# A change to a kernel

A Trainium2 kernel in raw Bass. Each change is traced through the code before it is run; then its result is given, and at the end why.

## The inputs

From the reference program:

~~~python
D_MODEL = 1024
BATCH = 1
SEQ = 2048
DEPTH = 2
GRID_W = 64
CTX_LEN = 256
HEAD_DIM = 64
N_Q_HEADS = 12
N_KV_HEADS = 4
Q_PER_KV = N_Q_HEADS // N_KV_HEADS
ATTN_W = N_Q_HEADS * HEAD_DIM
KV_W = N_KV_HEADS * HEAD_DIM
ROPE_THETA = 10000.0
ROPE_PAIRS = HEAD_DIM // 4
Q_BLOCK = 128
N_FGROUPS = 4
FGROUP_W = 64
FNET_W = N_FGROUPS * FGROUP_W
EVEN_MIX_W = ATTN_W + FNET_W
EVEN_IN_W = 2 * ATTN_W + 2 * KV_W + 2 * FNET_W
EVEN_SPLITS = [ATTN_W, 2 * ATTN_W, 2 * ATTN_W + KV_W, 2 * ATTN_W + 2 * KV_W, 2 * ATTN_W + 2 * KV_W + FNET_W]
MLSTM_HEADS = 4
MLSTM_HEAD_DIM = 256
MLSTM_W = MLSTM_HEADS * MLSTM_HEAD_DIM
CHUNK = 128
N_GATES = 4 * MLSTM_HEADS
ODD_IN_W = 5 * MLSTM_W + N_GATES
ODD_SPLITS = [MLSTM_W, 2 * MLSTM_W, 3 * MLSTM_W, 4 * MLSTM_W, 5 * MLSTM_W]
N_EVEN = (DEPTH + 1) // 2
N_ODD = DEPTH // 2
ALPHA = (2.0 * DEPTH) ** 0.25
BETA = (8.0 * DEPTH) ** -0.25
EPS = 1e-6
kernel_name = 'hybrid_gqa_fnet_mlstm_prefix_dit'
_drawn_inputs = setup_inputs
def setup_inputs(seed: int = 0) -> dict:
    key = jax.random.key(seed)
    ks = jax.random.split(key, 17)
    nrm = lambda k, shape, std: jax.random.normal(k, shape, jnp.float32) * std
    lin = jnp.linspace(3.0, 6.0, MLSTM_HEADS, dtype=jnp.float32)
    zer = jnp.zeros((MLSTM_HEADS,), jnp.float32)
    gate_base = jnp.concatenate([zer, lin, zer, lin])
    return {
        'x': nrm(ks[0], (BATCH, SEQ, D_MODEL), 1.0),
        'c': nrm(ks[1], (BATCH, D_MODEL), 1.0),
        'ctx': nrm(ks[2], (BATCH, CTX_LEN, D_MODEL), 1.0),
        'c_ctx': nrm(ks[3], (D_MODEL,), 1.0),
        'ada_w': nrm(ks[4], (DEPTH, D_MODEL, 3 * D_MODEL), 0.5 * D_MODEL ** -0.5),
        'ada_b': nrm(ks[5], (DEPTH, 3 * D_MODEL), 0.02),
        'post_ln_gain': 1.0 + nrm(ks[6], (DEPTH, D_MODEL), 0.02),
        'post_ln_bias': nrm(ks[7], (DEPTH, D_MODEL), 0.02),
        'even_w_in': nrm(ks[8], (N_EVEN, D_MODEL, EVEN_IN_W), D_MODEL ** -0.5),
        'even_q_gain': 1.0 + nrm(ks[9], (N_EVEN, HEAD_DIM), 0.02),
        'even_k_gain': 1.0 + nrm(ks[10], (N_EVEN, HEAD_DIM), 0.02),
        'even_f_gain': 1.0 + nrm(ks[11], (N_EVEN, N_FGROUPS, FGROUP_W), 0.02),
        'even_w_fmix': nrm(ks[12], (N_EVEN, N_FGROUPS, FGROUP_W, FGROUP_W), FGROUP_W ** -0.5),
        'even_w_out': nrm(ks[13], (N_EVEN, EVEN_MIX_W, D_MODEL), BETA * EVEN_MIX_W ** -0.5),
        'odd_w_in': nrm(ks[14], (N_ODD, D_MODEL, ODD_IN_W), D_MODEL ** -0.5),
        'odd_gate_bias': gate_base + nrm(ks[15], (N_ODD, N_GATES), 0.1),
        'odd_w_out': nrm(ks[16], (N_ODD, MLSTM_W, D_MODEL), BETA * MLSTM_W ** -0.5),
    }
def setup_inputs(seed=0):
    import zlib
    import numpy as np
    out = dict(_drawn_inputs(seed))
    spreads = {}
    factors = {'even_q_gain': 8.0, 'even_k_gain': 8.0, 'even_f_gain': 21.807}
    for name, (base, spread) in spreads.items():
        noise = np.random.default_rng([zlib.crc32(name.encode()), seed]).standard_normal(out[name].shape)
        drawn = base * np.exp(spread * noise) if base else spread * noise
        out[name] = __import__('jax').numpy.asarray(drawn.astype(out[name].dtype))
    for name, factor in factors.items():
        out[name] = (out[name] * factor).astype(out[name].dtype)
    return out
~~~

## The kernel

This version passes the check below. Parts that the changes do not touch are left out, as marked.

~~~python
from contextlib import ExitStack
import numpy as np
import concourse.bass as bass
from concourse import mybir
F32 = mybir.dt.float32
F32R = mybir.dt.float32r
ALU = mybir.AluOpType
ACT = mybir.ActivationFunctionType
AX = mybir.AxisListType
P = 128
D = 1024
KD = D // P
SEQ, CTX = 2048, 256
T = SEQ + CTX
NT = T // P
# ... lines 16 to 19 left out
NQ, NKV = 12, 4
# ... lines 21 to 25 left out
CH = 512
# ... lines 27 to 33 left out
VW = HD
class Memory:
# ... lines 36 to 39 left out
    def ps(self, name, shape=(P, 512)):
        return self.stack.enter_context(self.nc.psum_tensor(name, list(shape), F32))
# ... lines 42 to 64 left out
def modulation(nc, m, a, s, keep):
# ... lines 66 to 73 left out
    pcol = m.ps("mod_pcol")
    prow = [m.ps(f"mod_prow{i}") for i in range(2)]
# ... lines 76 to 92 left out
    with nc.Block() as block:
# ... lines 94 to 135 left out
        def _(pe):
            pe.wait_ge(rows_done, 2)
            nr = 0
            for n in range(2 * NCH):
                l, c = n // NCH, n % NCH
                pe.wait_ge(w_ld[n % 2], 16 * (n // 2 + 1))
                if c < 4:
                    if l == 1 and c == 0:
                        pe.wait_ge(col_done, 1)
                    for j in range(4):
                        t = 4 * c + j
                        for k in range(KD):
                            mm = nc.tensor.matmul(pcol[:, 2 * t:2 * t + 2], wbuf[:, n % 2, k, j * P:(j + 1) * P], sil[:, k, :],
                                                  start=(k == 0), stop=(k == KD - 1))
                    mm.then_inc(col_mm, 1)
                else:
                    for src in range(2 - l):
                        if nr >= 2:
                            pe.wait_ge(row_done, nr - 1)
                        for k in range(KD):
                            mm = nc.tensor.matmul(prow[nr % 2][:], sil_row[:, src, k, :], wbuf[:, n % 2, k, :], start=(k == 0), stop=(k == KD - 1))
                        mm.then_inc(row_mm, 1)
# ... lines 158 to 163 left out
def projections(nc, m, a, s, keep, layer):
# ... lines 165 to 168 left out
    GATED = (3, 6)[layer]
    NAR = CH if L0 else CH // 2
# ... lines 171 to 174 left out
    K, RING, NST, NACC, PIECES, NX = len(steps), 2, 3, 3, 2, 3
# ... lines 176 to 183 left out
    x = m.sb(tag + "x", [P, NX, D])
    stats, mv, rstd = m.sb(tag + "stats", [P, 2, 2, 6]), m.sb(tag + "mv", [P, 2, 2]), m.sb(tag + "rstd", [P, 2, 1])
    half, eps, warm = m.sb(tag + "half", [P, 1]), m.sb(tag + "eps", [P, 1]), m.sb(tag + "warm", [P, 1])
    tp = [m.ps(tag + f"tp{i}", (P, 2, 512)) for i in range(2)]
    acc = [m.ps(tag + f"acc{i}") for i in range(NACC)]
    if not L0:
# ... lines 190 to 192 left out
        gacc = m.ps(tag + "gacc")
# ... lines 194 to 198 left out
    x_ld, stats_done, var_done, rstd_done, xn_done = m.sem(tag + "x_ld", NX), m.sem(tag + "stats_d"), m.sem(tag + "var"), m.sem(tag + "rstd_d"), m.sem(tag + "xn")
    ready, tr_done, hf_dve, hf_act = m.sem(tag + "ready"), m.sem(tag + "tr"), m.sem(tag + "hf_dve"), m.sem(tag + "hf_act")
    w_ld, w_hi, w_lo = m.sem(tag + "w_ld"), m.sem(tag + "w_hi"), m.sem(tag + "w_lo")
    hi_done, lo_done, mm_done = m.sem(tag + "hi"), m.sem(tag + "lo"), m.sem(tag + "mm")
# ... lines 203 to 218 left out
    with nc.Block() as block:
        @block.sync
        def _(sp):
            def load_x(n):
                if n >= NX:
                    sp.wait_ge(tr_done, n - NX + 1)
                sp.dma_start(x[:, n % NX, :], x_src[n * P:(n + 1) * P, :]).then_inc(x_ld[n % NX], 16)
            for n in range(NX):
                load_x(n)
            for k, (c, t) in enumerate(steps):
                if c == 0 and t == 0:
                    load_x(NX)
# ... lines 231 to 236 left out
                at, width = (c * CH, CH) if L0 or c < GATED else (GATED * CH + (c - GATED) * NAR, NAR)
                sp.dma_start(out[t * P:(t + 1) * P, at:at + width], stage[:, k % NST, 0:width]).then_inc(stored[k % NST], 16)
# ... lines 239 to 244 left out
        def _(act):
# ... lines 246 to 297 left out
            for k, (c, t) in enumerate(steps):
# ... lines 299 to 303 left out
                if by_act[k]:
# ... lines 305 to 307 left out
                    nc.scalar.activation(stage[:, k % NST, :], acc[k % NACC][:], ACT.Silu if c else ACT.Copy).then_inc(out_act, 1)
# ... lines 309 to 313 left out
                elif c >= GATED:
                    act.wait_ge(mm_done, k + 1)
                    evicted(act, k - 1)
                    nc.scalar.activation(sg[:], acc[k % NACC][:], ACT.Sigmoid).then_inc(sg_done, 1)
# ... lines 318 to 353 left out
        def _(dve):
            V = nc.vector
            def statistics(n):
                p = n % 2
                dve.wait_ge(x_ld[n % NX], 16 * (n // NX) + 16)
                if n >= 2:
                    dve.wait_ge(rstd_done, n - 1)
                for h in range(2):
                    V.bn_stats(stats[:, p, h, :], x[:, n % NX, h * 512:(h + 1) * 512]).then_inc(stats_done, 1)
# ... lines 363 to 366 left out
            def normalise(n):
                p = n % 2
                dve.wait_ge(rstd_done, n + 1)
                V.tensor_scalar(x[:, n % NX, :], x[:, n % NX, :], mv[:, p, 0:1], rstd[:, p, :], ALU.subtract, ALU.mult).then_inc(xn_done, 1)
# ... lines 371 to 383 left out
            def out_of_psum(k):
# ... lines 385 to 391 left out
                if c < GATED:
                    V.tensor_copy(st, acc[k % NACC][:]).then_inc(out_done, 1)
                else:
                    i = k - first_of[GATED]
                    dve.wait_ge(sg_done, i + 1)
                    V.tensor_tensor(st[:, NAR:], acc[k % NACC][:, NAR:], sg[:, NAR:], ALU.mult).then_inc(sgz_done, 1)
# ... lines 398 to 422 left out
        def _(pe):
            def turned(n):
# ... lines 425 to 428 left out
                for k in range(KD):
                    tr = nc.tensor.transpose(tp[n % 2][:, k // 4, (k % 4) * P:(k % 4 + 1) * P], x[:, n % NX, k * P:(k + 1) * P], keep["ident"][:])
# ... lines 431 to 433 left out
            for k, (c, t) in enumerate(steps):
# ... lines 435 to 440 left out
                for i in range(KD):
                    if k == first_of[c] and i % KP == 0:
                        piece_low(pe, PIECES * c + i // KP)
                    mm = split_mm(nc, acc[k % NACC][:], h_hi[:, r, i, :], h_lo[:, r, i, :], whi[:, c % 2, i, :], wlo[:, c % 2, i, :], i == 0, i == KD - 1)
                mm.then_inc(mm_done, 1)
                if not L0 and c == 0:
# ... lines 447 to 450 left out
                    for i in range(KD):
                        mm = split_mm(nc, gacc[:, 0:P], wg_hi[:, i, :], wg_lo[:, i, :], h_hi[:, r, i, :], h_lo[:, r, i, :], i == 0, i == KD - 1)
                    mm.then_inc(g_mm, 1)
# ... lines 454 to 457 left out
def over_turns(eng, count, before, body, after=None):
# ... lines 459 to 473 left out
def heads(nc, m, a, s, keep, kres, vres):
    NHD, NU, NR_RAW = NQ + NKV, FW // HD, 3
    NS = NHD + NU
# ... lines 477 to 480 left out
    sq = m.sb("hd_sq", [P, NS, HD])
    ss, root, near, rs = m.sb("hd_ss", [P, NS]), m.sb("hd_root", [P, NS]), m.sb("hd_near", [P, NS]), m.sb("hd_rs", [P, 2, NS])
# ... lines 483 to 491 left out
    tp = [m.ps(f"hd_tp{i}") for i in range(NGR)]
# ... lines 493 to 500 left out
    with nc.Block() as block:
# ... lines 502 to 524 left out
        def _(act):
# ... lines 526 to 539 left out
            def out_of_psum(n):
                p = n % 2
                for g in range(NGR):
# ... lines 543 to 546 left out
                    dst = qt[:, p, 4 * g:4 * g + 4, :] if g < 3 else kres[:, 4 * (g - 3):4 * (g - 3) + 4, n * P:(n + 1) * P]
# ... lines 548 to 569 left out
        def _(pool):
# ... lines 571 to 580 left out
            for n in range(NT):
# ... lines 582 to 586 left out
                for i, (lo, hi) in enumerate(SPLIT):
                    x2 = raw[:, n % NR_RAW, lo * HD:hi * HD].rearrange("p (h d) -> p h d", d=HD)[:, :, 32:64]
                    nc.gpsimd.tensor_tensor(px2[:, :, lo:hi, :], x2.unsqueeze(1).broadcast_to([P, 2, hi - lo, 32]),
                                            table[:, p, :, 2 * i + 1, :].unsqueeze(2).broadcast_to([P, 2, hi - lo, 32]), ALU.mult).then_inc(px2_done, 1)
# ... lines 591 to 609 left out
        def _(dve):
# ... lines 611 to 618 left out
            V.tensor_scalar(gf[:], gf[:], 2.0 * float(HD) ** 0.5, None, ALU.mult).then_inc(g_done, 1)
            def low_part(n):
                p = n % 2
                dve.wait_ge(hi_done, 2 * n + 2)
                V.tensor_tensor(parts[:, p, 0:NQ, HD:P], rot[:, p, 0:NQ, :], parts[:, p, 0:NQ, 0:HD].bitcast(F32), ALU.subtract).then_inc(lo_done, 1)
                V.tensor_tensor(parts[:, p, NHD:, 0:HD], rot[:, p, NQ:NHD, :], parts[:, p, NQ:NHD, 0:HD].bitcast(F32), ALU.subtract).then_inc(lo_done, 1)
            for n in range(NT):
                p = n % 2
                dve.wait_ge(table_done, n + 1)
                if n:
                    dve.wait_ge(r1_done, n)
                    dve.wait_ge(r2_done, n)
                for i, (lo, hi) in enumerate(SPLIT):
                    x1 = raw[:, n % NR_RAW, lo * HD:hi * HD].rearrange("p (h d) -> p h d", d=HD)[:, :, 0:32]
                    V.tensor_tensor(px1[:, :, lo:hi, :], x1.unsqueeze(1).broadcast_to([P, 2, hi - lo, 32]),
                                    table[:, p, :, 2 * i, :].unsqueeze(2).broadcast_to([P, 2, hi - lo, 32]), ALU.mult).then_inc(px1_done, 1)
                dve.wait_ge(sq_done, 2 * n + 2)
                if n:
                    dve.wait_ge(root_done, n)
                    dve.wait_ge(near_done, 3 * n)
                V.tensor_reduce(ss[:], sq[:], AX.X, ALU.add).then_inc(ss_done, 1)
                if n:
                    low_part(n - 1)
                dve.wait_ge(root_done, n + 1)
                if n >= 2:
                    dve.wait_ge(rot_done, n - 1)
                    dve.wait_ge(un_half, n - 1)
                V.reciprocal(near[:], root[:]).then_inc(near_done, 1)
                dve.wait_ge(near_done, 3 * n + 1)
                V.scalar_tensor_tensor(near[:], ss[:], HD * EPS, near[:], ALU.add, ALU.mult).then_inc(near_done, 1)
                dve.wait_ge(near_done, 3 * n + 2)
                V.tensor_tensor(near[:], near[:], root[:], ALU.add).then_inc(near_done, 1)
                dve.wait_ge(near_done, 3 * n + 3)
                V.reciprocal(rs[:, p], near[:]).then_inc(rs_done, 1)
                dve.wait_ge(px1_done, 2 * n + 2)
                dve.wait_ge(px2_done, 2 * n + 2)
                if n:
                    dve.wait_ge(rot_done, n)
                V.tensor_tensor(turn[:, :, 0:32], px1[:, 0], px2[:, 1], ALU.subtract).then_inc(r1_done, 1)
                dve.wait_ge(r1_done, n + 1)
                dve.wait_ge(r2_done, n + 1)
                dve.wait_ge(rs_done, n + 1)
                if n >= 2:
                    dve.wait_ge(lo_done, 2 * n - 2)
                V.tensor_tensor(rot[:, p], turn[:], rs[:, p, 0:NHD].unsqueeze(2).broadcast_to([P, NHD, HD]), ALU.mult).then_inc(rot_done, 1)
            low_part(NT - 1)
        @block.tensor
        def _(pe):
            pe.wait_ge(fixed_done, 3)
            for n in range(NT):
                p = n % 2
                pe.wait_ge(lo_done, 2 * n + 2)
                for g in range(NGR):
                    if n:
                        pe.wait_ge(tr_out[g], n)
                    for i in range(4):
                        tr = nc.tensor.transpose(tp[g][:, i * P:(i + 1) * P], parts[:, p, 4 * g + i, :].bitcast(F32), keep["ident"][:])
                    tr.then_inc(tr_done[g], 1)
def attention(nc, m, a, s, keep, kres, vres, tag, q0, nq, nb, nk):
    W = nq * P
    NP, NB = nk // 2, QPK * nb
    LAT = NP > 1
    TOTAL = NKV * NB
    RING, QB = 6, 2 if LAT else TOTAL
    U = 3 if LAT else 1
    C = NP // U
    spans = [(x, min(512, nk * P - x)) for x in range(0, nk * P, 512)]
    NS = len(spans)
    NX = nq * NS
    AHEAD = (2, 2, 2, 2, 2, 2, 2, 2, 0) if LAT else (0,)
    EXTRA = 2
    IN_DVE, IN_POOL = (0, 1, 3), (2, 5, 4, 6, 7, 8)
    qa, qb = m.sb(tag + "qa", [P, QB, W], F32R), m.sb(tag + "qb", [P, QB, W], F32R)
    qx = m.sb(tag + "qx", [P, QB, W], F32R) if LAT else qa
    e = m.sb(tag + "e", [P, RING, 2, W])
    mx = m.sb(tag + "mx", [P, NX])
    negm = m.sb(tag + "negm", [P, QB, nq], F32R)
    acc_d, acc_p = m.sb(tag + "acc_d", [P, 2, W]), m.sb(tag + "acc_p", [P, 2, W])
    asum, ot = m.sb(tag + "asum", [P, 2, W]), m.sb(tag + "ot", [P, 2, W])
    rden = m.sb(tag + "rden", [P, nq])
# ... lines 699 to 706 stand in the diff
    st_mm, e_done, pv_mm = m.sem(tag + "st_mm"), m.sem(tag + "e"), m.sem(tag + "pv_mm")
    add_d, add_p, comb_done, asum_done = (m.sem(tag + x) for x in ("add_d", "add_p", "comb", "asum"))
    ot_done, fold_mm, rden_done, o_done = (m.sem(tag + x) for x in ("ot", "fold_mm", "rden", "o"))
    stored = m.sem(tag + "stored", 2)
    fixed = lambda n: isinstance(n, int)
    def over_blocks(eng, body):
        if not LAT:
            for n in range(TOTAL):
                body(n // NB, n, n, n, (n + 1) // NB)
            return
        V = NB // 2
        for g in range(NKV):
            lead = 2 if g == 0 else 1
            for x in range(2 * lead):
                body(g, NB * g + x, x % 2, V * g + x // 2, g)
            with eng.Fori(lead, V - 1) as v:
                for p in range(2):
                    body(g, v * 2 + (NB * g + p), p, v + V * g, g)
            for p in range(2):
                n = NB * g + NB - 2 + p
                body(g, n, p, n // 2, g + p if n < TOTAL - 1 else None)
    use = lambda n, v: (v if LAT else 0)
    pair = lambda p, j: (NP * p + j) % RING
    prev_p = lambda p, back: (p - back) % 2 if LAT else p - back
    with nc.Block() as block:
        @block.sync
        def _(sp):
            sp.dma_start(fold[:], a["fold"]).then_inc(fold_ld, 16)
            def load_x(n, p):
                h = n // nb
                cols = bass.ds((q0 + (n % nb) * nq) * P, W)
                sp.dma_start(qx[:, p, :].bitcast(F32), s["q"][bass.ds(h, 1), :, cols].rearrange("h p n -> p (h n)")).then_inc(x_ld[p], 16)
            def load(n, p):
                h = n // nb
                cols = bass.ds((q0 + (n % nb) * nq) * P, W)
                sp.dma_start(qa[:, p, :].bitcast(F32), s["q"][bass.ds(h, 1), :, cols].rearrange("h p n -> p (h n)")).then_inc(q_ld[p], 16)
                sp.dma_start(qb[0:HD, p, :].bitcast(F32), s["q"][bass.ds(h, 1), 0:HD, cols].rearrange("h p n -> p (h n)")).then_inc(q_ld[p], 16)
            def row(n, p):
                sp.wait_ge(negm_done, n + 1)
                if fixed(n) and n == 0:
                    sp.wait_ge(zero_done, 1)
                for i in range(nq):
                    sp.dma_start(qb[HD:HD + 1, p, i * P:(i + 1) * P].bitcast(F32), negm[:, p, i:i + 1].bitcast(F32)).then_inc(row_ld[p], 16)
            def store(n, p):
                sp.wait_ge(o_done, n + 1)
                h = n // nb
                rows = bass.ds((q0 + (n % nb) * nq) * P, W)
                sp.dma_start(s["attn"][rows, bass.ds(h * HD, HD)].rearrange("(t p) d -> p t d", p=P), o[:, p % 2]).then_inc(stored[p % 2], 16)
            for n in range(QB):
                if LAT:
                    load_x(n, n)
                load(n, n)
            row(0, 0)
            if not LAT:
                for n in range(1, TOTAL):
                    row(n, n)
            def body(g, n, p, v, nxt):
                more = LAT and not (fixed(n) and n + 2 >= TOTAL)
                if more:
                    sp.wait_ge(sx_mm, (n + 1) * NX)
                    load_x(n + 2, p)
                if LAT and nxt is not None:
                    row(n + 1, 1 - p)
                if not (fixed(n) and n == 0):
                    store(n - 1, prev_p(p, 1))
                if more:
                    sp.wait_ge(st_mm, (n + 1) * NP)
                    load(n + 2, p)
            over_blocks(sp, body)
            store(TOTAL - 1, TOTAL - 1)
            for i in range(2):
                sp.wait_ge(stored[i], 16 * (TOTAL // 2))
        @block.scalar
        def _(act):
            def weights(n, p, j):
                k = n * NP + j
                act.wait_ge(st_mm, k + 1)
                if not (fixed(k) and k < RING):
                    act.wait_ge(pv_mm, k - RING + 1)
                    if not LAT:
                        act.wait_ge(asum_done, k - RING + 1)
                    else:
                        old, b = (j - RING, n) if j >= RING else (j + NP - RING, n - 1)
                        if old in IN_DVE:
                            act.wait_ge(add_d, b * 2 + max(IN_DVE.index(old), 1))
                        else:
                            act.wait_ge(add_p, b * 5 + max(IN_POOL.index(old), 1))
                nc.scalar.activation(e[:, pair(p, j), :, :], st[(NP * p + j) % 2][:, :, 0:W], ACT.Exp).then_inc(e_done, 1)
            def out(n, p):
                act.wait_ge(pv_mm, (n + 1) * NP)
                if not (fixed(n) and n < 2):
                    act.wait_ge(fold_mm, n - 1)
                nc.scalar.activation(ot[:, p % 2, :], acc[:, 0:W], ACT.Copy).then_inc(ot_done, 1)
            def body(g, n, p, v, nxt):
                if not (fixed(n) and n == 0):
                    out(n - 1, prev_p(p, 1))
                for j in range(NP):
                    weights(n, p, j)
            over_blocks(act, body)
            out(TOTAL - 1, TOTAL - 1)
        @block.gpsimd
        def _(pool):
            nc.gpsimd.memset(ones[:], 1.0).then_inc(ones_done, 1)
            def sums(n, p):
                pool.wait_ge(e_done, n * NP + 6)
                if not (fixed(n) and n == 0):
                    pool.wait_ge(asum_done, n)
                nc.gpsimd.tensor_tensor(acc_p[:], e[:, pair(p, 2)], e[:, pair(p, 5)], ALU.add).then_inc(add_p, 1)
                for i, j in enumerate(IN_POOL[2:]):
                    pool.wait_ge(e_done, n * NP + j + 1)
                    pool.wait_ge(add_p, n * 5 + i + 1)
                    nc.gpsimd.tensor_tensor(acc_p[:], acc_p[:], e[:, pair(p, j)], ALU.add).then_inc(add_p, 1)
                pool.wait_ge(add_d, n * 2 + 2)
                pool.wait_ge(add_p, n * 5 + 5)
                nc.gpsimd.tensor_tensor(acc_p[:], acc_p[:], acc_d[:], ALU.add).then_inc(comb_done, 1)
                pool.wait_ge(comb_done, n + 1)
                if not (fixed(n) and n < 2):
                    pool.wait_ge(fold_mm, n - 1)
                nc.gpsimd.tensor_tensor(asum[:, p % 2, :], acc_p[:, 0, :], acc_p[:, 1, :], ALU.add).then_inc(asum_done, 1)
            def body(g, n, p, v, nxt):
                if LAT:
                    sums(n, p)
            if LAT:
                over_blocks(pool, body)
        @block.vector
        def _(dve):
            V = nc.vector
            V.memset(qb[HD:P].bitcast(F32), 0.0).then_inc(zero_done, 1)
            def maxima(n, p, x):
# ... lines 836 to 842 stand in the diff
                    dve.wait_ge(row_ld[p], v * (16 * nq))
                V.tensor_reduce(negm[:, p, :], mx[:].rearrange("p (s c) -> p s c", s=nq), AX.X, ALU.max, negate=True).then_inc(negm_done, 1)
            def add(n, p, i):
                dve.wait_ge(e_done, n * NP + IN_DVE[i + 1] + 1)
                if i == 0:
                    if not (fixed(n) and n == 0):
                        dve.wait_ge(comb_done, n)
                    V.tensor_tensor(acc_d[:], e[:, pair(p, 0)], e[:, pair(p, 1)], ALU.add).then_inc(add_d, 1)
                else:
                    dve.wait_ge(add_d, n * 2 + i)
                    V.tensor_tensor(acc_d[:], acc_d[:], e[:, pair(p, IN_DVE[i + 1])], ALU.add).then_inc(add_d, 1)
            def norm(n, p, v):
                dve.wait_ge(fold_mm, n + 1)
                V.reciprocal(rden[:], fo[:, 0:nq * (HD + 1)].rearrange("p (s d) -> p s d", s=nq)[:, :, HD]).then_inc(rden_done, 1)
                dve.wait_ge(rden_done, n + 1)
                if not (fixed(n) and n < 2):
                    dve.wait_ge(stored[p % 2], v * 16)
                V.tensor_tensor(o[:, p % 2], fo[:, 0:nq * (HD + 1)].rearrange("p (s d) -> p s d", s=nq)[:, :, 0:HD],
                                rden[:].unsqueeze(2).broadcast_to([P, nq, HD]), ALU.mult).then_inc(o_done, 1)
            def body(g, n, p, v, nxt):
                started = not (fixed(n) and n == 0)
                if not LAT:
                    dve.wait_ge(e_done, n + 1)
                    if n >= 2:
                        dve.wait_ge(fold_mm, n - 1)
                    V.tensor_tensor(asum[:, p % 2, :], e[:, pair(p, 0), 0, :], e[:, pair(p, 0), 1, :], ALU.add).then_inc(asum_done, 1)
                    if started:
                        norm(n - 1, p - 1, (n - 1) // 2)
                    return
                x = 0
                def some(count):
                    nonlocal x
                    if nxt is not None:
                        for i in range(x, x + count):
                            maxima(n + 1, 1 - p, i)
                        x += count
                for j in range(NP):
                    if j and j % C == 0:
                        some(EXTRA)
                        add(n, p, j // C - 1)
                    some(AHEAD[j])
                    if j == 7 and nxt is not None:
                        bias(n + 1, 1 - p, v + p)
                    if j == 8 and started:
                        norm(n - 1, 1 - p, v - 1 + p)
            for n in range(1 if LAT else TOTAL):
                for x in range(NX):
                    maxima(n, n, x)
                bias(n, n, 0)
            over_blocks(dve, body)
            norm(TOTAL - 1, TOTAL - 1, (TOTAL - 1) // 2)
        @block.tensor
        def _(pe):
            mm = nc.tensor.matmul
# ... lines 897 to 907 stand in the diff
                    pe.wait_ge(q_ld[p], (v + 1) * 32 if LAT else 32)
                    pe.wait_ge(row_ld[p], (v + 1) * (16 * nq) if LAT else 16 * nq)
                if not (fixed(k) and k < 2):
                    pe.wait_ge(e_done, k - 1)
                dst = st[(NP * p + j) % 2]
                for t in range(2):
                    keys = slice((2 * j + t) * P, (2 * j + t + 1) * P)
                    mm(dst[:, t, 0:W], kres[:, g, keys], qa[:, p, :], start=True, stop=False)
                    y = mm(dst[:, t, 0:W], kres[:, NKV + g, keys], qb[:, p, :], start=False, stop=True)
                y.then_inc(st_mm, 1)
            def values(g, n, p, j):
                pe.wait_ge(e_done, n * NP + j + 1)
                if j == 0 and not (fixed(n) and n == 0):
                    pe.wait_ge(ot_done, n)
                for t in range(2):
                    y = mm(acc[t * HD:(t + 1) * HD, 0:W], vres[:, 2 * j + t, g, :], e[:, pair(p, j), t, :], start=(j == 0), stop=(j == NP - 1))
                y.then_inc(pv_mm, 1)
            def folded(n, p):
                pe.wait_ge(ot_done, n + 1)
# ... lines 927 to 932 stand in the diff
                    y = mm(fo[:, at + HD:at + HD + 1], asum[:, p % 2, cols], ones[:], start=True, stop=True)
                y.then_inc(fold_mm, 1)
            def body(g, n, p, v, nxt):
                started = not (fixed(n) and n == 0)
                last_g = (n - 1) // NB if fixed(n) else g
                if not LAT:
                    scores(g, n, p, 0, 0)
                    if started:
                        values(last_g, n - 1, p - 1, 0)
                    if n >= 2:
                        folded(n - 2, p - 2)
                    return
                x = 0
                def some(count):
                    nonlocal x
                    if nxt is not None:
                        for i in range(x, x + count):
                            high_scores(n + 1, 1 - p, v + p, nxt, i)
                        x += count
                for j in range(NP):
                    if j == 0 and started:
                        for i in range(NP - C, NP):
                            values(last_g, n - 1, 1 - p, i)
                    if j and j % C == 0:
                        some(EXTRA)
                        for i in range(j - C, j):
                            values(g, n, p, i)
                    some(AHEAD[j])
                    scores(g, n, p, v, j)
                    if j == 7 and started:
                        folded(n - 1, 1 - p)
            pe.wait_ge(fold_ld, 16)
            pe.wait_ge(ones_done, 1)
            for n in range(1 if LAT else TOTAL):
                for x in range(NX):
                    high_scores(n, n, 0, n // NB, x)
            over_blocks(pe, body)
            n = TOTAL - 1
            if LAT:
                for j in range(NP - C, NP):
                    values(NKV - 1, n, 1, j)
                folded(n, 1)
            else:
                values(NKV - 1, n, n, 0)
                folded(n - 1, n - 1)
                folded(n, n)
class OutWeights:
    def __init__(self, nc, m, layer, w):
        tag = f"ow{layer}_"
        self.nc, self.w, self.tag = nc, w, tag
        self.whi, self.wlo = m.sb(tag + "whi", [P, KD, D], F32R), m.sb(tag + "wlo", [P, KD, D], F32R)
        self.wst = m.sb(tag + "wst", [P, D])
    def signals(self, m):
        self.ld, self.hi, self.lo = (m.sem(self.tag + x) for x in ("ld", "hi", "lo"))
    def load(self, eng, k):
        eng.wait_ge(self.lo, k)
        eng.dma_start(self.wst[:], self.w[bass.ds(k * P, P), :]).then_inc(self.ld, 16)
    def high_part(self, act, k):
        act.wait_ge(self.ld, k * 16 + 16)
        self.nc.scalar.activation(self.whi[:, k, :], self.wst[:], ACT.Copy).then_inc(self.hi, 1)
    def low_part(self, pool, k):
        pool.wait_ge(self.hi, k + 1)
        self.nc.gpsimd.tensor_tensor(self.wlo[:, k, :], self.wst[:], self.whi[:, k, :].bitcast(F32), ALU.subtract).then_inc(self.lo, 1)
def fourier(nc, m, a, s, keep, out_weights):
    jobs = ((0, CT, "dft_ctx"), (CT, LT, "dft_lat"))
    H = LT // 2
    u = m.sb("fo_u", [P, NT, FW])
    ev, od = m.sb("fo_ev", [P, H - 1, FW]), m.sb("fo_od", [P, H - 1, FW])
    z = m.sb("fo_z", [P, H + 1 + 2, 3, FW])
    tabs = [m.sb("fo_" + name, [P, 2, R, P]) for _, R, name in jobs]
    head_tab, mix = m.sb("fo_head", [P, 2, P]), m.sb("fo_mix", [P, 2, P])
    g12 = m.sb("fo_g", [P, 2, 2, P])
    yt = m.sb("fo_yt", [P, 2, 4, P])
    o = m.sb("fo_o", [P, 2, FW])
    pg, py, po = m.ps("fo_pg"), [m.ps(f"fo_py{i}") for i in range(2)], [m.ps(f"fo_po{i}") for i in range(2)]
    ld, chain, z_done = m.sem("fo_ld"), m.sem("fo_chain"), m.sem("fo_z_done")
    g_mm, g_done = m.sem("fo_g_mm"), m.sem("fo_g_done")
    y_mm, y_out, o_mm, o_out, stored = m.sem("fo_y_mm"), m.sem("fo_y_out"), m.sem("fo_o_mm"), m.sem("fo_o_out"), m.sem("fo_stored", 2)
    out_weights.signals(m)
    outs = [(j, R, r, (H + 1 + r if j == 0 else min(r, R - r)), j == 1 and r > H) for j, (_, R, _) in enumerate(jobs) for r in range(R)]
    with nc.Block() as block:
# ... lines 1014 to 1074 left out
        def _(pe):
            pe.wait_ge(ld, 80)
            for c in range(2):
                for h in range(2):
                    mm = nc.tensor.matmul(pg[:, (2 * c + h) * P:(2 * c + h + 1) * P], head_tab[:, c, :], mix[:, h, :], start=True, stop=True)
            mm.then_inc(g_mm, 1)
            pe.wait_ge(z_done, 1)
            def mixed(n):
# ... lines 1083 to 1087 left out
                for h in range(2):
                    for c in range(2):
                        mm = nc.tensor.matmul(po[n % 2][:, h * P:(h + 1) * P], yt[:, n % 2, 2 * h + c, :], g12[:, c, h, :], start=(c == 0), stop=(c == 1))
                mm.then_inc(o_mm, 1)
            for n, (j, R, r, slot, conj) in enumerate(outs):
# ... lines 1093 to 1098 left out
                for h in range(2):
                    cols = slice(h * P, (h + 1) * P)
                    for c, terms in enumerate((((re, co), (im, si)), ((re, si), (nim, co)))):
# ... lines 1102 to 1104 left out
                        for i, (lhs, rhs) in enumerate(terms):
                            mm = nc.tensor.matmul(dst, lhs[:, cols], rhs, start=(i == 0), stop=(i == len(terms) - 1))
                mm.then_inc(y_mm, 1)
# ... lines 1108 to 1110 left out
def mixer_out(nc, m, a, s, keep, layer, out, out_weights):
# ... lines 1112 to 1128 left out
    tp, acc = [m.ps(tag + f"tp{i}", (P, 2, 512)) for i in range(2)], [m.ps(tag + f"acc{i}", (P, 2, 512)) for i in range(2)]
    const = m.sem(tag + "const")
    in_ld, x_ld, y_done, x_used = m.sem(tag + "in_ld", 2), m.sem(tag + "x_ld", 2), m.sem(tag + "y_done", 2), m.sem(tag + "x_used", 2)
    tr_done, hi_done, lo_done = m.sem(tag + "tr"), m.sem(tag + "hi"), m.sem(tag + "lo")
    mm_done, chain, var_done, rstd_done = m.sem(tag + "mm"), m.sem(tag + "chain"), m.sem(tag + "var"), m.sem(tag + "rstd_d")
# ... lines 1134 to 1136 left out
    with nc.Block() as block:
# ... lines 1138 to 1206 left out
        def _(dve):
            dve.wait_ge(const, 16 * (4 if L0 else 3))
            K = 3
            def post(n, p, v):
# ... lines 1211 to 1214 left out
                nc.vector.tensor_tensor(r[:], acc[p][:].rearrange("p a n -> p (a n)"), gate[:, kind, :], ALU.mult).then_inc(acc_out, 1)
# ... lines 1216 to 1229 left out
                assert c.n == K
# ... lines 1231 to 1250 left out
        def _(pe):
            def products(n, p):
# ... lines 1253 to 1255 left out
                for h in range(2):
                    for k in range(KD):
                        mm = split_mm(nc, acc[p][:, h, :], y_hi[:, p, k, :], y_lo[:, p, k, :], whi[:, k, h * CH:(h + 1) * CH], wlo[:, k, h * CH:(h + 1) * CH], k == 0, k == KD - 1)
                mm.then_inc(mm_done, 1)
# ... lines 1260 to 1271 left out
def gate_rows(nc, m, a, s, keep, mrow, cols, dec):
    R = NR
# ... lines 1274 to 1281 left out
    tp = [m.ps(f"gr_tp{i}") for i in range(2)]
    pd = m.ps("gr_pd")
# ... lines 1284 to 1290 left out
    with nc.Block() as block:
# ... lines 1292 to 1363 left out
        def _(pe):
# ... lines 1365 to 1377 left out
            for r in range(2 * MH):
                mm = nc.tensor.matmul(pd[:, r * NT:(r + 1) * NT], sel[:, r, :], decr[:], start=True, stop=True)
            mm.then_inc(d_mm, 1)
def mlstm(nc, m, a, s, keep, mrow, cols, dec, out_weights):
# ... lines 1382 to 1395 left out
    tp = [m.ps(f"ml_tp{i}") for i in range(2)]
    psc, pmx, pin, pst = m.ps("ml_psc"), m.ps("ml_pmx"), m.ps("ml_pin"), m.ps("ml_pst")
    pup = m.ps("ml_pup", (P, 2, 512))
    const, ready = m.sem("ml_const"), m.sem("ml_ready")
    ld = [[m.sem(f"ml_ld{d}{p}") for p in range(2)] for d in range(2)]
    col_done, tr_done, tr_out, sc_mm, mx_mm = (m.sem("ml_" + x) for x in ("col", "tr", "tr_out", "sc", "mx"))
# ... lines 1402 to 1405 left out
    NU = len(U)
    TURNS = LT // 2
    assert TURNS == KD
# ... lines 1409 to 1411 left out
    with nc.Block() as block:
# ... lines 1413 to 1544 left out
        def _(pe):
            mm = nc.tensor.matmul
            def update(u, base):
# ... lines 1548 to 1550 left out
                for k in range(2):
                    x = mm(pup[:, k, 0:VC], kb[:, d, p, hh * MD + k * P:hh * MD + (k + 1) * P], vw[:, u % 2, :], start=True, stop=True)
# ... lines 1553 to 1556 left out
            with pe.Fori(0, TURNS) as v:
# ... lines 1558 to 1565 left out
                def scores(u):
# ... lines 1567 to 1569 left out
                    for k in range(2):
                        x = mm(psc[:, 0:P], qkt[:, u % 2, 2 + k, :], qkt[:, u % 2, k, :], start=(k == 0), stop=(k == 1))
                    x.then_inc(sc_mm, 1)
                    pe.wait_ge(dw_done, b + u)
                    mm(pmx[:, 0:P], sel[:, d * MH + hh, :], mrow[:, bass.ds(chunk(v, p, d) * P, P)], start=True, stop=False)
                    mm(pmx[:, 0:P], keep["ident"][:], mask[:, d, :], start=False, stop=True).then_inc(mx_mm, 1)
                def outputs(u):
# ... lines 1577 to 1579 left out
                    mm(pin[:, 0:VC], sw[:, u % 2, :], vb[:, d, p, hh, :], start=True, stop=True).then_inc(in_mm, 1)
                    pe.wait_ge(inter_done, b + u)
                    pe.wait_ge(up_done, b + NU + max(u - 2 * MH + 1, 0) if u >= 2 * MH else b + u + 2 * MH + 1)
                    for k in range(2):
                        x = mm(pst[:, 0:VC], qkt[:, u % 2, k, :], state[:, d, hh, k, :], start=(k == 0), stop=(k == 1))
# ... lines 1585 to 1625 left out
def tables():
# ... lines 1627 to 1636 left out
    for name, length in (("dft_lat", SEQ), ("dft_ctx", CTX)):
        R = length // P
        p, r, mm = np.arange(P)[:, None, None], np.arange(R)[None, :, None], np.arange(P)[None, None, :]
        ang = 2 * np.pi * ((p * (R * mm + r)) % length) / length
# ... lines 1641 to 1652 left out
def program(nc, a, out):
# ... lines 1654 to 1678 left out
    kres, vres = m.sb("kres", [P, 2 * NKV, T], F32R), m.sb("vres", [P, NT, NKV, VW])
    attention_stack, m.stack = m.stack, ExitStack()
    heads(nc, m, a, s, keep, kres, vres)
    m.end()
    attention(nc, m, a, s, keep, kres, vres, "ac_", 0, CT, 1, CT)
    m.end()
    attention(nc, m, a, s, keep, kres, vres, "al_", CT, 4, LT // 4, NT)
# ... lines 1686 to 1717 left out
~~~

## The check

Each version is built for the chip and then run in the instruction-level simulator with its race detector on. The run must end, and the outputs must be finite and agree with the reference within bounds. A version can fail by a data race, a semaphore race, a deadlock, NaN or inf, wrong values, a read of memory that it has not written, or a refusal by the build. The simulator fills memory that was never written with NaN and refuses most reads of bytes that still belong to an earlier tile.

## Change 1, to the kernel above

~~~diff
--- before.py
+++ after.py
@@ -699,8 +699,11 @@
     o = m.sb(tag + "o", [P, 2, nq, HD])
     fold, ones = m.sb(tag + "fold", [P, P]), m.sb(tag + "ones", [P, 1])
     st = [m.ps(tag + f"st{i}", (P, 2, 512)) for i in range(2)]
-    sx = [m.ps(tag + f"sx{i}") for i in range(2)]
-    acc, fo = m.ps(tag + "acc"), m.ps(tag + "fo")
+    slots = [m.ps(tag + f"sx{i}") for i in range(3)]
+    acc = m.ps(tag + "acc")
+    fo = slots[2]
+    NSX = 3 if LAT else 2
+    assert not LAT or (NX + 1) % NSX == 0 and NX % NSX == 2
     fold_ld, ones_done, zero_done = m.sem(tag + "fold_ld"), m.sem(tag + "ones"), m.sem(tag + "zero")
     x_ld, q_ld, row_ld = (m.sem(tag + x, QB) for x in ("x_ld", "q_ld", "row_ld"))
     sx_mm, sx_max, negm_done = m.sem(tag + "sx_mm"), m.sem(tag + "sx_max"), m.sem(tag + "negm")
@@ -836,7 +839,7 @@
                 dve.wait_ge(sx_mm, n * NX + x + 1)
                 if x == 0 and not (fixed(n) and n == 0):
                     dve.wait_ge(negm_done, n)
-                V.tensor_reduce(mx[:, x:x + 1], sx[(NX * p + x) % 2][:, 0:spans[x % NS][1]], AX.X, ALU.max).then_inc(sx_max, 1)
+                V.tensor_reduce(mx[:, x:x + 1], slots[x % NSX][:, 0:spans[x % NS][1]], AX.X, ALU.max).then_inc(sx_max, 1)
             def bias(n, p, v):
                 dve.wait_ge(sx_max, (n + 1) * NX)
                 if not (fixed(n) and n < QB):
@@ -897,11 +900,13 @@
             def high_scores(n, p, v, g, x):
                 if x == 0:
                     pe.wait_ge(x_ld[p], (v + 1) * 16) if LAT else pe.wait_ge(q_ld[p], 32)
-                if not (fixed(n) and n == 0 and x < 2):
-                    pe.wait_ge(sx_max, n * NX + x - 1)
+                if not (fixed(n) and n == 0 and x < NSX):
+                    pe.wait_ge(sx_max, n * NX + x + 1 - NSX if x < 2 or x >= NSX or not LAT else n * NX)
+                if LAT and x == 2 and not (fixed(n) and n < 3):
+                    pe.wait_ge(o_done, n - 2)
                 lo, width = spans[x % NS]
                 i = x // NS
-                mm(sx[(NX * p + x) % 2][:, 0:width], qx[:, p, i * P:(i + 1) * P], kres[:, g, lo:lo + width], start=True, stop=True).then_inc(sx_mm, 1)
+                mm(slots[x % NSX][:, 0:width], qx[:, p, i * P:(i + 1) * P], kres[:, g, lo:lo + width], start=True, stop=True).then_inc(sx_mm, 1)
             def scores(g, n, p, v, j):
                 k = n * NP + j
                 if j == 0:
@@ -927,6 +932,8 @@
                 pe.wait_ge(asum_done, n + 1)
                 if not (fixed(n) and n == 0):
                     pe.wait_ge(o_done, n)
+                if LAT:
+                    pe.wait_ge(sx_max, TOTAL * NX if fixed(n) and n + 2 >= TOTAL else n * NX + (2 * NX + 18))
                 for i in range(nq):
                     at, cols = i * (HD + 1), slice(i * P, (i + 1) * P)
                     mm(fo[:, at:at + HD], ot[:, p % 2, cols], fold[:, 0:HD], start=True, stop=True)
~~~

### Trace

1. The diff, hunk by hunk.
 - Allocation: two `sx` banks plus `fo` become `slots`, three one-bank tensors, with `fo = slots[2]`. `NSX` is 3 for LAT and 2 otherwise, and an assert on NX is added.
 - `maxima` (DVE): reads `slots[x % NSX]` instead of `sx[(NX * p + x) % 2]`.
 - `high_scores` (PE): the wait on `sx_max` has a new value, there is a new wait on `o_done` at x == 2, and the destination is `slots[x % NSX]`.
 - `folded` (PE): there is a new wait on `sx_max` before `fo` is written.

2. Sizes. The latent call has nq=4, nb=LT//4=4 (LT being 16 tiles) and nk=18. This gives NP=9, NB=12, TOTAL=48, spans 512x4 plus 256, NS=5 and NX=20. The assert holds, since 21 % 3 = 0 and 20 % 3 = 2. The context call has nq=2 and nk=2, so NP=1, NX=2, TOTAL=12 and NSX=2.
 PSUM before: st 2x2 banks, sx 2, acc 1, fo 1, making 8. After: st 4, slots 3, acc 1, making 8. The Trainium skill on PSUM gives 8 banks of 2 KiB per partition, so it fits. A 512-wide fp32 span fills one bank, and `fo` uses 4*65=260 columns.

3. Context call. `(2 * p + x) % 2` equals `x % 2`, so the banks are the same. The wait is `n * NX + x + 1 - 2`, the old value n*2+x-1. The exempted case, n=0 with x<2, is also the same. `fo` is slots[2], which no score uses. The added LAT waits are skipped. Nothing changes here.

4. Can the wait in `folded` deadlock in the latent call? In body n, PE calls `folded(n - 1)` at j=7, after `some(AHEAD[7])`. The running count of high scores per body is 2, 4, 6, then 10 at j=3 (EXTRA included), 12, 14, 18 at j=6 and 20 at j=7. So all twenty for block n+1 are issued before it.
 The wait is (n-1)*20+58 = (n+1)*20+18, meaning item 17 of block n+1, the last user of slot 2, has been reduced. For n=1 that is 58. DVE reaches those maxima at j=6 and needs only `add(n, 1)` before them, waiting on e_done n*9+4, which PE has already fed.
 The norm that needs this fold comes later on DVE, at j=8. At the tail, body 46 folds 45 with 958, which is reachable (total 960). Body 47 folds 46 with the clamp 960. The final fold of 47 is also clamped. No cycle forms.

5. Does slot 2 hold a live `fo` when scores come back to it? `high_scores(N, 2)` waits `o_done >= N-2`, which means norm(N-3) is complete. The last fold before it was folded(N-3), in body N-2. N=3 waits for o_done 1, which is norm(0), performed in body 1 at j=8. N<3 has no earlier fold, since folded(0) comes in body 1 at j=7. That sharing is ordered in both directions by the two new waits.

6. Slots 0 and 1 inside a block. For x>=3 the previous user of the slot is x-3, and the wait n*20+x-2 means items 0..x-3 of the block are reduced. For x=5: n*20+3, so item 2 is done. For x=19: n*20+17, so item 16 is done. These are right.

7. Across the block boundary. The slot index restarts with x: item 18 is in slot 0, item 19 in slot 1, then item 0 of the next block is in slot 0 and item 1 in slot 1. The reuse distance there is two items, not three.
 For x=0 in block n, slot 0 was last read by item 18 of block n-1, which is complete only at sx_max = n*20-1. The code waits for n*20+0+1-3 = n*20-2, which proves item 17 only.
 For x=1 the need is n*20 (item 19) and the wait is n*20-1 (item 18).
 For x=2 both branches of the conditional give n*20.
 So the waits at x=0 and x=1 are each one short.

8. Does something else order them? Block 1, first trip: PE's prologue issues high_scores(0, 0..19), with item 18 waiting for 16 and item 19 for 17. Body 0 follows at j=0. `started` is False, so `values` is skipped, and `some(2)` runs high_scores(1, 0) before `scores(0, ...)`.
 Its other wait is `x_ld[1] >= 16`, met by the SP preload `load_x(1, 1)`, which waits for no maxima. Its sx_max wait is 18. The `row_ld` wait that would imply bias(0), and hence all twenty maxima, sits in `scores` after it.
 At sx_max = 18 DVE starts the reduction of item 18 from slot 0, whose matmul is already done, while PE is released to overwrite slot 0. High_scores(1, 1) then waits for 19, just as DVE starts reading item 19 from slot 1.

9. Middle trip, block n+1 within body n. Before the high scores PE runs values(n-1, 6..8), waiting on e_done, and earlier folded(n-2), whose sx_max wait is n*20+18, again item 17. The Exp instructions behind e_done depend on add_d no later than DVE's j=3 work of body n-1, which precedes maxima(n, 18). Pool's sums depend on add_d up to j=6, still earlier than 18 and 19. `load_x(n+1)` waits on sx_mm only. None of these orders the reads of items 18 and 19.

10. The consequence. A PE write and a DVE read meet in one bank with all partitions in common. The Trainium skill on PSUM says such a pair raises PSUM_COLLISION and that the hardware does not arbitrate. In the block 1 case the release of the write coincides with the start of the read, so it is not a remote interleaving.

11. Weighing. The context call, space, the slot 2 sharing and the tail counts hold. The boundary waits for x=0 and x=1 leave a PE write of slots 0 and 1 unordered with DVE's reductions, first at block 1, before any output of the latent attention. Wrong maxima could follow, but they only shift the softmax bias and come after the race. The forecast is a data race, with a PSUM bank conflict.

Verdict before the run: it fails with a data race (chance of passing: 4 in 100).

### Result

The version failed with a data race.

~~~text
PsumBankConflict: PSUM bank conflict (core 0): PE WRITE(al_sx0) and the earlier DVE READ(al_sx0) both use PSUM bank 4, partitions 0-31, and nothing orders them: the earlier instruction is DVE instruction #588 and engine PE is only synchronized with DVE instructions through #587.
Prior Instruction I-10569 : DVE TensorReduce wait:S[al_sx_mm]>=19 out=[dt.float32@al_mx_set+18:[[20, 128], [1, 1]]] in=[dt.float32@al_sx0_set:[[512, 128], [1, 512]]] op=AluOpType.max axis=AxisListType.X  update:S[al_sx_max]++1
Current Instruction I-12544 :  PE Matmult wait:S[al_sx_max]>=18 out=[dt.float32@al_sx0_set:[[512, 128], [1, 512]]] in=[dt.float32r@kres_set:[[18432, 128], [1, 512]], dt.float32r@al_qx_set+512:[[1024, 128], [1, 128]]] start_tensor_calc=True stop_tensor_calc=True tile_size=(128, 128) tile_position=(0, 0)  update:S[al_sx_mm]++1
~~~

## Trying a fix

Steps 7 and 8 found this. The message's DVE read is item 18 of block 0 (`al_mx_set+18`), in `al_sx0`. The PE write, `high_scores(1, 1, ...)` at x = 0, waits for `al_sx_max` >= 18; 19 is needed. At x = 1 the wait must likewise be 20.

~~~diff
--- before.py
+++ after.py
@@ -902,5 +902,5 @@
                     pe.wait_ge(x_ld[p], (v + 1) * 16) if LAT else pe.wait_ge(q_ld[p], 32)
                 if not (fixed(n) and n == 0 and x < NSX):
-                    pe.wait_ge(sx_max, n * NX + x + 1 - NSX if x < 2 or x >= NSX or not LAT else n * NX)
+                    pe.wait_ge(sx_max, n * NX + x - (1 if x < 2 or not LAT else 2))
                 if LAT and x == 2 and not (fixed(n) and n < 3):
                     pe.wait_ge(o_done, n - 2)
~~~

At x = 0 and 1 the waits become n*20-1 and n*20, covering items 18 and 19 of the block before. These equal the original kernel's counts, so they bring no new cycle. From x = 2 on, the values stay n*20+x-2, and the context call keeps n*2+x-1. No space is added. What remains is a hidden fault in sharing slot 2 with `fo`; its waits on `o_done` and `sx_max` recount correctly, so a pass is likely. Chance of passing: 94 in 100.

The patched version passed the check.

The run confirms that the waits at x = 0 and 1 order the boundary in the simulator; the patched version was not run on a chip. The patch cures the fault and adds no order beyond each bank's last reader. It gives up one item of run-ahead at those two places and keeps the three banks from x = 2 on. The two waits for slot 2 passed together, so neither is proven alone. The printed code shows no other place to mend.

## Why change 1 failed

Unless something else orders the two, a wait before reusing a bank must cover that bank's last reader. The bank is picked by `slots[x % NSX]`, which restarts at each block. As NX % NSX is 2, the distance is three inside a block but two across the boundary for x = 0 and 1, where `n * NX + x + 1 - NSX` still assumes three.

Before the change, `(NX * p + x) % 2` alternated two banks without a break, since NX is even, and `n * NX + x - 1` counted the last reader everywhere.

On a chip the fault would do harm too: by the Trainium skill's PSUM page, a TensorE write against a VectorE read in one bank and quadrant mostly gives the reader wrong data.

The trace in hindsight. The forecast was right. Step 7 decided it, and step 8 found the very pair of the message.

Step 4 is false in "needs only `add(n, 1)` before them": `add(n, 0)` runs first on DVE and waits for `comb_done` n, and each `maxima` waits for `sx_mm`. The no-cycle finding stands, and the patched version ran to its end.

The failing run settles step 8's question whether another wait orders block 1's pair. It does not show step 9's later blocks or the boundary at x = 1, which the patched version mends with the wait for n*20. Step 11's "only shift the softmax bias" was not tested by a run.

To carry over. When a ring of PSUM banks is indexed by a counter that restarts each block, and the block length is not a multiple of the ring, recompute the reuse distance at the boundary and check the wait of each of the first items against the last reader of its bank.
